# A change to a kernel

A Trainium2 kernel in raw Bass. Each change is traced through the code before it is run; then its result is given, and at the end why.

## The inputs

From the reference program:

~~~python
D_MODEL = 1024
BATCH = 1
SEQ = 512
DEPTH = 2
GRID_W = 64
N_MIXERS = 2
NA_HEADS = 16
NA_HEAD_DIM = D_MODEL // NA_HEADS
NA_KH = 8
NA_KW = 16
DA_HEADS = 8
DA_HEAD_DIM = D_MODEL // (2 * DA_HEADS)
Q_BLOCK = 128
T5_BUCKETS = 32
T5_MAX_DIST = 128
D_FF = 2816
CONV_WIDTH = 3
PLE_DIM = 256
N_NORMS = 5
N_A_LAYERS = (DEPTH + 1) // 2
N_B_LAYERS = DEPTH // 2
EPS = 1e-6
DEPTH_2 = 1
CHUNK = 64
HEAD_DIM = 64
N_MIX_HEADS = D_MODEL // HEAD_DIM
MLA_HEADS = N_MIX_HEADS // 4
RWKV_HEADS = (N_MIX_HEADS - MLA_HEADS) // 2
GDN_HEADS = N_MIX_HEADS - MLA_HEADS - RWKV_HEADS
RWKV_WIDTH = RWKV_HEADS * HEAD_DIM
MLA_WIDTH = MLA_HEADS * HEAD_DIM
GDN_WIDTH = GDN_HEADS * HEAD_DIM
MIX_WIDTH = RWKV_WIDTH + MLA_WIDTH + GDN_WIDTH
RWKV_DECAY_LORA = 64
RWKV_ICLR_LORA = 64
RWKV_GATE_LORA = 128
RWKV_GN_EPS = 64e-5
MLA_NOPE_DIM = 64
MLA_ROPE_DIM = 32
MLA_QK_DIM = MLA_NOPE_DIM + MLA_ROPE_DIM
MLA_V_DIM = HEAD_DIM
MLA_Q_LORA = 256
MLA_KV_LORA = 128
ROPE_BASE = 10000.0
def setup_inputs(seed=0):
    out = dict(first_inputs(seed))
    for name, value in second_inputs(seed + 1).items():
        if name != "x":
            out[name + "_2"] = value
    return out
def setup_inputs(seed=0):
    import zlib
    import numpy as np
    out = dict(_drawn_inputs(seed))
    spreads = {}
    factors = {'t5_table': 3.665,
     'ffn_conv_b': 3.503,
     'rwkv_w2_2': 8.0,
     'rwkv_a0_2': 8.0,
     'rwkv_k_k_2': 2.976,
     'rwkv_k_a_2': 2.774,
     'rwkv_gn_g_2': 8.0,
     'rwkv_gn_b_2': 53.357,
     'mla_q_norm_g_2': 8.0,
     'mla_w_uq_2': 2.777,
     'mla_kv_norm_g_2': 8.0,
     'mla_q_qk_g_2': 8.0,
     'mla_k_qk_g_2': 8.0,
     'gdn_o_norm_g_2': 7.171,
     'ln_ffn_g_2': 4.636,
     'rwkv_r_k_2': 2.807}
    for name, (base, spread) in spreads.items():
        noise = np.random.default_rng([zlib.crc32(name.encode()), seed]).standard_normal(out[name].shape)
        drawn = base * np.exp(spread * noise) if base else spread * noise
        out[name] = jnp.asarray(drawn.astype(out[name].dtype))
    for name, factor in factors.items():
        out[name] = (out[name] * factor).astype(out[name].dtype)
    return out
~~~

## The kernel

This version passes the check below. Parts that the changes do not touch are left out, as marked.

~~~python
import math
from contextlib import ExitStack
import numpy as np
import concourse.bass as bass
from concourse import mybir
F32 = mybir.dt.float32
F32R = mybir.dt.float32r
I32 = mybir.dt.int32
ALU = mybir.AluOpType
ACT = mybir.ActivationFunctionType
AX = mybir.AxisListType
LN_EXP = "natural_log_exp_and_others"
P = 128
S = 512
# ... lines 15 to 18 left out
NA_HEADS, NA_KH, NA_KW = 16, 8, 16
QC = 16
NB = GRID_W // QC
KC = 32
KEY_BASE = [min(max(QC * b - NA_KW // 2, 0), GRID_W - KC) for b in range(NB)]
BIAS_W = 48
# ... lines 25 to 34 left out
MIX_T = 3
MLA_HEADS, MLA_QK, MLA_NOPE, MLA_ROPE = 4, 96, 64, 32
GN_EPS = 64e-5
IN_T = 27
# ... lines 39 to 46 left out
def _params():
    at = 0
    for name, n in ([(f"g{i}{j}", DT) for i in range(2) for j in range(5)]
                    + [(f"cw{i}{j}", FT) for i in range(2) for j in range(3)] + [(f"cb{i}", FT) for i in range(2)]
                    + [("q_scale", 3 * DT), ("subln", 1), ("ln_mix", DT), ("ln_ffn", DT), ("mu", 11), ("w0", MIX_T), ("a0", MIX_T),
# ... lines 52 to 124 left out
class Program:
# ... lines 126 to 138 left out
    def c(self, name, rows=slice(0, P)):
        at, n = CONSTS[name]
        return self.const[rows, at:at + n]
    def p(self, name, j=0, rows=slice(0, P)):
        return self.par[rows, PARAMS[name] + j:PARAMS[name] + j + 1]
# ... lines 144 to 157 left out
class Stage:
# ... lines 159 to 176 left out
    def ps(self, name, shape):
        return self.ctx.enter_context(self.k.nc.psum_tensor(f"{self.name}_{name}", shape, F32))
class Splitter:
    def __init__(self, k, st, rhs_tiles, rhs_slots=None):
# ... lines 181 to 187 left out
    def round_chunk(self, act, turn, c):
# ... lines 189 to 192 left out
        act.activation(self.w_hi[:, c % 2, :], k.ring[:, g % RING, :], ACT.Copy).then_inc(self.w_rounded, 1)
# ... lines 194 to 198 left out
    def round_rhs(self, act, src, slot):
        act.activation(self.r_hi[:, slot, :], src, ACT.Copy).then_inc(self.rhs_rounded, 1)
# ... lines 201 to 204 left out
    def multiply(self, pe, psum, c, block, rhs_slot, start, stop):
        cols = slice(block * P, block * P + P)
# ... lines 207 to 231 left out
class Front:
    def __init__(self, k, st, splitter, rhs=None, pre=None, post=None, post_summed=False):
        self.k, self.s, self.rhs, self.pre, self.post, self.post_summed = k, splitter, rhs, pre, post, post_summed
        self.own_squares = 0 if post_summed or not post else DT
        if pre:
            self.ms = st.ps("ms", [P, 2, S])
# ... lines 238 to 244 left out
    def scalar(self, act):
        k, s = self.k, self.s
        if self.pre:
            act.preload_act_table_set(LN_EXP)
        s.round_chunk(act, 0, 0)
        if self.post:
# ... lines 251 to 254 left out
            act.activation(k.rstd[:, :], self.ms[:, 0, :], ACT.Ln, scale=1.0 / D, bias=k.eps[:, 0:1]).then_inc(self.lned, 1)
            act.wait_ge(self.lned, 1)
            act.activation(self.r1[:, :], k.rstd[:, :], ACT.Exp, scale=-0.5).then_inc(self.r1_done, 1)
        for j in range(DT):
            if self.pre:
                if self.post:
                    act.wait_ge(self.added, j + 1)
                act.activation(s.r_hi[:, j, :], k.X[:, j, :], ACT.Copy, scale=k.p(self.pre, j)).then_inc(s.rhs_rounded, 1)
# ... lines 263 to 267 left out
    def scalar_rstd(self, act):
        k = self.k
        if self.pre:
# ... lines 271 to 274 left out
            act.activation(k.rstd[:, :], self.ms[:, 1, :], ACT.Ln, scale=1.0 / D, bias=k.eps[:, 0:1]).then_inc(self.lned, 1)
# ... lines 276 to 359 left out
def project(k, name, n_tiles, rhs, evacuation, pre=None, post=None, post_summed=False):
    with Stage(k, name) as st:
        sp_ = Splitter(k, st, DT)
        front = Front(k, st, sp_, rhs, pre, post, post_summed)
        acc = st.ps("acc", [P, 4, S])
# ... lines 365 to 414 left out
def accumulate(k, name, n_blocks, rhs, dst=None):
    with Stage(k, name) as st:
        sp_ = Splitter(k, st, n_blocks, 2)
        acc = st.ps("acc", [P, DT, S])
        tile_done = st.sem("tile_done")
        g0 = k.g
        with k.nc.Block() as block:
# ... lines 422 to 462 left out
            def _(act):
# ... lines 464 to 471 left out
                if dst is not None:
                    for o in range(1, DT, 2):
                        wait_tile(act, o)
                        act.activation(dst[:, o, :], acc[:, o, :], ACT.Copy)
# ... lines 476 to 485 left out
def copied_out(k, dst):
    def evacuation(st, acc, tile_done, bank_free):
        squared, gathered = st.sem("squared"), st.sem("gathered")
        def scalar(act, turn, j):
            tile_done(act, turn, j)
            act.activation(k.H[:, turn * 4 + j, :], acc[:, j % 4, :], ACT.Square).then_inc(squared, 1)
            act.activation(dst[:, turn * 4 + j, :], acc[:, j % 4, :], ACT.Copy).then_inc(bank_free, 1)
# ... lines 493 to 508 left out
def ffn_in_out(k, layer, mid):
    cw = [PARAMS[f"cw{layer}{j}"] for j in range(3)]
    cb = PARAMS[f"cb{layer}"]
    def evacuation(st, acc, tile_done, bank_free):
# ... lines 513 to 520 left out
        def vector(dve, turn, j):
            f, b = j // 2, j // 2 % 2
            def col(at):
# ... lines 524 to 532 left out
            dve.tensor_scalar(conv[:, b, :], gate[:, b, 1:S + 1], col(cw[1]), col(cb), ALU.mult, ALU.add).then_inc(step, 1)
            for side, at in ((0, 0), (1, 2)):
                dve.wait_ge(step, turn * 6 + (3 * f + 2 + side))
                dve.scalar_tensor_tensor(out=conv[:, b, :], in0=gate[:, b, at:at + S], scalar=col(cw[at]),
# ... lines 537 to 551 left out
def neighborhood(k, qkv, out):
    KEYS = GRID_H * KC
    with Stage(k, "na") as st:
# ... lines 555 to 558 left out
        bias = st.sb("bias", [P, 2, NB, KEYS])
# ... lines 560 to 565 left out
        s_ps = st.ps("s_ps", [P, 2, NB, KEYS])
        t_ps = st.ps("t_ps", [P, 2 * NB, P])
        o_ps = st.ps("o_ps", [P, NB, 64])
        ot_ps = st.ps("ot_ps", [P, NB, P])
# ... lines 570 to 576 left out
        def turn_out(act, pair):
            act.activation(out[:, pair, :].rearrange("p (r b c) -> p b r c", b=NB, c=QC),
                           ot_ps[:, :, :].rearrange("p b (r c) -> p b r c", c=QC), ACT.Copy).then_inc(ot_out, 1)
        with k.nc.Block() as block:
# ... lines 581 to 587 left out
            def _(pool):
                mask = k.c("na_mask").rearrange("p (b j) -> p b j", b=NB)
                for h in range(NA_HEADS):
# ... lines 591 to 599 left out
                    for b in range(NB):
                        at = KEY_BASE[b] - QC * b + BIAS_W - KC
                        ins = pool.tensor_tensor(bias[:, h % 2, b, :].rearrange("p (i j) -> p i j", j=KC),
# ... lines 603 to 606 left out
            def _(pe):
# ... lines 608 to 615 left out
                for h in range(NA_HEADS + 3):
                    if h < NA_HEADS:
                        rows = slice(64 * (h % 2), 64 * (h % 2) + 64)
# ... lines 619 to 621 left out
                        for b in range(NB):
                            mm = pe.matmul(s_ps[:, h % 2, b, :], qg[rows, h // 2 % 2, b, :],
                                           grid(8 + h // 2, rows, slice(KEY_BASE[b], KEY_BASE[b] + KC)),
# ... lines 625 to 655 left out
            def _(act):
                for n in range(NB * 2 * 2):
                    b, half, quad = n // 4, n // 2 % 2, n % 2
                    act.wait_ge(v_turned, n + 1)
                    act.activation(vt[:, b, half, 512 * quad:512 * quad + 512],
                                   t_ps[:, (n % 2) * 4:(n % 2) * 4 + 4, :].rearrange("p a b -> p (a b)"),
                                   ACT.Copy).then_inc(v_out, 1)
                for h in range(NA_HEADS + 1):
                    g = h - 1
                    if g >= 0:
# ... lines 666 to 668 left out
                        act.activation(et[:, g % 2, :, :], t_ps[:, :, :], ACT.Copy).then_inc(et_out, 1)
                    if h < NA_HEADS:
                        act.wait_ge(maxed, h + 1)
                        for b in range(NB):
                            act.activation(e[:, h % 2, b, :], e[:, h % 2, b, :], ACT.Exp, bias=nmax[:, h % 2, b:b + 1],
# ... lines 674 to 680 left out
            def _(dve):
# ... lines 682 to 690 left out
                for h in range(NA_HEADS + 2):
# ... lines 692 to 697 left out
                    if h < NA_HEADS:
# ... lines 699 to 702 left out
                        dve.tensor_tensor(e[:, h % 2, :, :], s_ps[:, h % 2, :, :], bias[:, h % 2, :, :],
# ... lines 704 to 715 left out
def differential(k, qkv, out):
    W = 896
    NBLK = DA_HEADS * TT
    with Stage(k, "da") as st:
# ... lines 720 to 738 left out
        s_ps = st.ps("s_ps", [P, 2, 2, S])
        t_ps = st.ps("t_ps", [P, TT, P])
        o_ps = st.ps("o_ps", [P, 2, S])
        m_ps = st.ps("m_ps", [P, S])
# ... lines 743 to 750 left out
        with k.nc.Block() as block:
# ... lines 752 to 764 left out
            def _(pe):
                pe.wait_ge(loaded, 32)
                for half in range(2):
                    pe.matmul(o_ps[0:DA_HEADS, half, :], table[:, :], k.c("onehot", slice(0, T5_BUCKETS))[:, 512 * half:512 * half + 512],
# ... lines 769 to 783 left out
                for n in range(NBLK + 3):
                    if n < NBLK:
# ... lines 786 to 788 left out
                        for m in range(2):
                            rows = slice(64 * m, 64 * m + 64)
# ... lines 791 to 875 left out
            def _(act):
                act.preload_act_table_set(LN_EXP)
                act.wait_ge(prep, 2)
                act.activation(lexp[:, :], lsum[:, :], ACT.Exp).then_inc(lam_exped, 1)
                for half in range(2):
                    act.wait_ge(t5_ps, half + 1)
                    act.activation(t5[:, 512 * half:512 * half + 512], o_ps[0:DA_HEADS, half, :], ACT.Copy).then_inc(t5_out, 1)
                for n in range(2 * TT):
                    act.wait_ge(v_turned, n + 1)
                    act.activation(vt[:, n // 2, 512 * (n % 2):512 * (n % 2) + 512],
                                   t_ps[:, :, :].rearrange("p a b -> p (a b)"), ACT.Copy).then_inc(v_out, 1)
                def flip_copy(h, half):
# ... lines 888 to 890 left out
                    act.activation(rel[:, h % 2, half * W // 2:(half + 1) * W // 2], m_ps[:, 0:W // 2], ACT.Copy).then_inc(flip_out, 1)
                flip_copy(0, 0)
                flip_copy(0, 1)
                def head_out(h):
# ... lines 895 to 897 left out
                    act.activation(out[:, h, :], o_ps[:, h % 2, :], ACT.Copy).then_inc(o_out, 1)
                    act.wait_ge(o_out, h + 1)
                    act.activation(sq[:, h % 2, :], out[:, h, :], ACT.Square).then_inc(squared, 1)
                def mean_out(h):
# ... lines 902 to 904 left out
                    act.activation(ms[:, h % 4, :], m_ps[:, :], ACT.Copy, scale=1.0 / P).then_inc(ms_out, 1)
                def rsqrt(group):
                    act.wait_ge(ms_out, 4 * group + 4)
                    act.activation(ms[:, :, :], ms[:, :, :], ACT.Ln, bias=k.eps[:, 0:1]).then_inc(lned, 1)
                    act.wait_ge(lned, group + 1)
                    act.activation(ms[:, :, :], ms[:, :, :], ACT.Exp, scale=-0.5).then_inc(rs_done, 1)
                for n in range(NBLK + 3):
# ... lines 912 to 917 left out
                    if 0 <= g < NBLK:
# ... lines 919 to 921 left out
                        act.activation(wt[:, g % 2, :, :], t_ps[:, :, :], ACT.Copy).then_inc(wt_out, 1)
                    g = n - 1
                    if 0 <= g < NBLK:
                        act.wait_ge(inverted, 2 * g + 1)
                        act.activation(e[:, g % 2, 0, :], e[:, g % 2, 0, :], ACT.Copy, scale=inv[:, g % 2, 0:1]).then_inc(half_scaled, 1)
                    if n < NBLK:
                        act.wait_ge(maxed, n + 1)
                        for m in range(2):
                            act.activation(e[:, n % 2, m, :], e[:, n % 2, m, :], ACT.Exp, bias=nmax[:, n % 2, m:m + 1],
# ... lines 931 to 940 left out
def embedding_gate(k, layer, m):
    with Stage(k, f"ple{layer}") as st:
# ... lines 943 to 948 left out
        acc = st.ps("acc", [P, 4, S])
# ... lines 950 to 952 left out
        with k.nc.Block() as block:
# ... lines 954 to 972 left out
                for f in range(DT):
                    pe.wait_ge(scaled, f + 5) if f < 4 else pe.wait_ge(prod_done, f - 3)
                    c = DT + f // 4
                    pe.wait_ge(k.chunk_split, g0 + c + 1)
                    for b in range(PLE_T):
                        mm = sp_.multiply(pe, acc[:, f % 4, :], c, (f % 4) * PLE_T + b, DT + b, b == 0, b == PLE_T - 1)
                    mm.then_inc(proj_done if f % 4 < 3 else k.chunk_done, 1)
            def proj_wait(eng, f):
                if f % 4 < 3:
                    eng.wait_ge(proj_done, 3 * (f // 4) + f % 4 + 1)
                else:
                    eng.wait_ge(k.chunk_done, g0 + DT + f // 4 + 1)
            @block.vector
            def _(dve):
                front.vector(dve)
                for f in range(DT):
                    sp_.split_chunk(dve, 0, f + 2)
                    if f == 0:
                        front.vector_rstd(dve)
                        for b in range(PLE_T):
                            sp_.split_rhs(dve, pt[:, b, :], DT + b, DT + b + 1)
                    dve.wait_ge(k.chunk_done, g0 + f + 1)
                    if f >= 2:
                        dve.wait_ge(gated, f - 1)
                    dve.tensor_tensor(pre[:, f % 2, :], acc[:, f % 4, :], k.rstd[:, :], ALU.mult).then_inc(scaled, 1)
                for f in range(DT):
                    proj_wait(dve, f)
                    dve.wait_ge(gated, f + 1)
                    if f >= 2:
                        dve.wait_ge(added, f - 1)
                    dve.tensor_tensor(prod[:, f % 2, :], acc[:, f % 4, :], gate[:, f, :], ALU.mult).then_inc(prod_done, 1)
            @block.scalar
            def _(act):
                front.scalar(act)
                for f in range(DT):
                    sp_.round_chunk(act, 0, f + 2)
                    if f == 0:
                        front.scalar_rstd(act)
                        act.wait_ge(loaded, 16)
                        for b in range(PLE_T):
                            sp_.round_rhs(act, pt[:, b, :], DT + b)
                    act.wait_ge(scaled, f + 1)
                    act.activation(gate[:, f, :], pre[:, f % 2, :], ACT.Sigmoid).then_inc(gated, 1)
            @block.gpsimd
            def _(pool):
                front.gpsimd(pool)
                for f in range(DT):
                    pool.wait_ge(prod_done, f + 1)
                    pool.tensor_tensor(k.X[:, f, :], k.X[:, f, :], prod[:, f % 2, :], ALU.add).then_inc(added, 1)
        k.g += DT + 2
def layer(k, i):
    with ExitStack() as ctx:
        qkv = ctx.enter_context(k.nc.sbuf_tensor(f"qkv{i}", [P, 3 * DT, S], F32))
        project(k, f"qkv{i}", 3 * DT, None, scaled_out(k, qkv, "q_scale"), pre=f"g{i}0")
        (differential if i else neighborhood)(k, qkv, k.H)
    with ExitStack() as ctx:
        m = ctx.enter_context(k.nc.sbuf_tensor(f"m{i}", [P, DT, S], F32))
        project(k, f"wo{i}", DT, k.H, copied_out(k, m))
        with ExitStack() as inner:
            mid = inner.enter_context(k.nc.sbuf_tensor(f"mid{i}", [P, FT, S], F32))
            project(k, f"fin{i}", 2 * FT, None, ffn_in_out(k, i, mid), pre=f"g{i}2", post=(m, f"g{i}1"), post_summed=True)
            accumulate(k, f"fout{i}", FT, mid, m)
        embedding_gate(k, i, m)
R_R, R_K, R_V, R_WA, R_G = 0, 3, 6, 9, 10
M_Q, M_KV = 11, 13
G_Q, G_K, G_V, G_GATE, MISC = 14, 17, 20, 23, 26
ROOT_E = math.exp(-0.5)
def rwkv_features(k, pi, kr, bi, ki, pc):
    with Stage(k, "rw") as st:
        zt = st.sb("zt", [P, 3, S])
        def z(t, rows=slice(0, P), at=slice(0, S)):
            return k.H[rows, t, at] if t < DT else zt[rows, t - DT, at]
        def tiles(x):
            return x.rearrange("p (t s) -> p t s", s=P)
        def kk(i):
            return kr[:, i, :, 0, :]
        lora = st.sb("lora", [P, 3, 384])
        omm = st.sb("omm", [P, 11])
        omka = st.sb("omka", [P, MIX_T])
        tw = st.sb("tw", [P, S])
# ... lines 1053 to 1059 stand in the diff
             "squared", "ss_done", "ln_done", "rn_done", "rk_done", "bs_done", "chain", "tile_done", "copied"))
        order = [9, 10, 3, 4, 5, 0, 1, 2, 6, 7, 8]
        mu = PARAMS["mu"]
        with k.nc.Block() as block:
            @block.sync
            def _(sp):
                sp.dma_start(lora[:, :, :], k.dram["lora"]).then_inc(loaded, 16)
            @block.tensor
            def _(pe):
                pe.wait_ge(loaded, 16)
                pe.wait_ge(tw_done, 1)
# ... lines 1071 to 1081 stand in the diff
                    pe.wait_ge(rk_done, i + 1)
                    pe.matmul(bs_ps[:, :], k.c("heads"), cw[:, i % 2, :], start=True, stop=True).then_inc(bs_done, 1)
            @block.scalar
            def _(act):
                act.wait_ge(prep, 1)
                for n, t in enumerate(order):
                    act.activation(z(t), pi[:, t, :], ACT.Copy, scale=omm[:, t:t + 1]).then_inc(zt_done, 1)
# ... lines 1089 to 1101 stand in the diff
                        act.wait_ge(tile_done, i - 1)
                    act.wait_ge(kk0_done, i + 1)
                    act.activation(tiles(sq[:, b, :]), kk(i), ACT.Square).then_inc(squared, 1)
                    act.wait_ge(ss_done, i + 1)
                    act.activation(sq[:, b, :], ss_ps[:, :], ACT.Ln, bias=k.eps[:, 0:1]).then_inc(ln_done, 1)
                    act.wait_ge(ln_done, i + 1)
                    act.activation(sq[:, b, :], sq[:, b, :], ACT.Exp, scale=-0.5).then_inc(rn_done, 1)
                    act.wait_ge(cum, 2 * i + 2)
                    act.activation(ew[:, b, :], cw[:, b, :], ACT.Exp).then_inc(exps, 1)
                    act.activation(en[:, b, :], cw[:, b, :], ACT.Exp, scale=-1.0).then_inc(exps, 1)
                    act.activation(ld[i], ld[i], ACT.Exp).then_inc(exps, 1)
                    act.activation(pi[:, R_V + i, :], z(R_V + i), ACT.Copy).then_inc(copied, 1)
            @block.vector
            def _(dve):
                link = linker(dve, chain)
                dve.tensor_scalar(omm[:, :], k.par[:, mu:mu + 11], -1.0, 1.0, ALU.mult, ALU.add).then_inc(prep, 1)
                link(dve.tensor_scalar(omka[:, :], k.par[:, PARAMS["k_a"]:PARAMS["k_a"] + MIX_T], -1.0, 1.0, ALU.mult, ALU.add))
                for n, t in enumerate(order):
                    dve.wait_ge(zt_done, n + 1)
# ... lines 1121 to 1127 stand in the diff
                    dve.tensor_scalar(kk(i), tiles(z(R_K + i)), k.p("k_k", i), None, ALU.mult).then_inc(kk0_done, 1)
                    dve.wait_ge(gates, 3 * i + 3)
                    link(dve.tensor_scalar(ld[i], ld[i], -ROOT_E, None, ALU.mult))
                    dve.tensor_tensor_scan(cw[:, b, :], k.c("restart"), ld[i], 0.0, ALU.mult, ALU.add).then_inc(cum, 1)
                    dve.wait_ge(cum, 2 * i + 1)
# ... lines 1133 to 1138 stand in the diff
                    dve.wait_ge(exps, 3 * i + 3)
                    dve.scalar_tensor_tensor(out=cw[:, b, :], in0=z(R_R + i), scalar=k.p("r_k", i),
                                             in1=ki[:, i, :], op0=ALU.mult, op1=ALU.mult).then_inc(rk_done, 1)
                    link(dve.tensor_tensor(kr[:, i, :, 0, :], kk(i), tiles(ld[i]), ALU.mult))
                    link(dve.tensor_tensor(kr[:, i, :, 1, :], tiles(z(R_R + i)), tiles(ew[:, b, :]), ALU.mult))
                    link(dve.tensor_tensor(bi[:, i, :], bi[:, i, :], en[:, b, :], ALU.mult))
                    link(dve.tensor_tensor(ki[:, i, :], ki[:, i, :], en[:, b, :], ALU.mult))
# ... lines 1146 to 1151 stand in the diff
        cv8 = st.sb("cv8", [P, S])
        def cv(t, at=slice(0, S)):
            return k.H[:, t, at] if t < DT else cv8[:, at]
        hr = slice(64, 70)
        x, ax, sp_, gl = (st.sb(n, [P, S]) for n in ("x", "ax", "sp_", "gl"))
        ea = st.sb("ea", [P, 2])
        sq = st.sb("sq", [P, 2, S])
        sqs = [sq[:, 0, :], sq[:, 1, :], ax[:, :]]
        ss_ps = st.ps("ss_ps", [P, 2, S])
        bb_ps = st.ps("bb_ps", [P, 2, S])
        c_ps = st.ps("c_ps", [P, S])
        (c0, conv_done, silued, squared, ss_done, ln_done, rn_done, normed, chain, beta_done, x_done, e_done, l_done,
         gc_done, gl_done, rows_done, bb_done, bb_used, cols_ps, achain) = (st.sem(n) for n in (
             "c0", "conv_done", "silued", "squared", "ss_done", "ln_done", "rn_done", "normed", "chain", "beta_done",
             "x_done", "e_done", "l_done", "gc_done", "gl_done", "rows_done", "bb_done", "bb_used", "cols_ps", "achain"))
        with k.nc.Block() as block:
            @block.scalar
            def _(act):
                for t in range(9):
                    act.activation(cv(t), pi[:, G_Q + t, :], ACT.Copy, scale=k.p("gc3", t)).then_inc(c0, 1)
                act.activation(rows[hr, 1, :], pi[32:38, MISC, :], ACT.Sigmoid).then_inc(beta_done, 1)
                act.activation(ea[hr, 0:1], k.p("a_log", 0, hr), ACT.Exp).then_inc(beta_done, 1)
                act.wait_ge(x_done, 2)
                act.activation(sp_[hr, :], ax[hr, :], ACT.Exp).then_inc(e_done, 1)
                act.wait_ge(e_done, 1)
                act.activation(sp_[hr, :], sp_[hr, :], ACT.Ln, bias=1.0).then_inc(l_done, 1)
                act.wait_ge(gl_done, 1)
                act.activation(rows[hr, 2, :], rows[hr, 0, :], ACT.Exp).then_inc(rows_done, 1)
                act.activation(rows[hr, 3, :], gl[hr, :], ACT.Exp).then_inc(rows_done, 1)
                def silu(t):
                    act.wait_ge(conv_done, 3 * t + 3)
                    act.activation(pi[:, G_Q + t, :], cv(t), ACT.Silu).then_inc(silued, 1)
                def square(n):
                    act.wait_ge(silued, n + 1)
                    if n >= 3:
                        act.wait_ge(normed, n - 2)
                    act.activation(sqs[n % 3], pi[:, G_Q + n, :], ACT.Square).then_inc(squared, 1)
                for t in range(6):
                    silu(t)
                act.preload_act_table_set(LN_EXP)
                square(0)
                for n in range(6):
                    if n < 5:
                        square(n + 1)
                    act.wait_ge(ss_done, n + 1)
                    act.activation(sqs[n % 3], ss_ps[:, n % 2, :], ACT.Ln, bias=k.eps[:, 0:1]).then_inc(ln_done, 1)
                    act.wait_ge(ln_done, n + 1)
                    act.activation(sqs[n % 3], sqs[n % 3], ACT.Exp, scale=-0.5).then_inc(rn_done, 1)
                for t in range(6, 9):
                    silu(t)
            @block.tensor
            def _(pe):
                pe.wait_ge(rows_done, 2)
                pe.wait_ge(beta_done, 2)
                pe.wait_ge(gc_done, 1)
                for kind in range(4):
                    for t in range(TT):
                        at = (kind * TT + t) * 6
                        mm = pe.matmul(c_ps[:, at:at + 6], rows[hr, kind, t * P:t * P + P], k.c("ident", hr)[:, 64:70],
                                       start=True, stop=True)
                mm.then_inc(cols_ps, 1)
                for n in range(6):
                    pe.wait_ge(squared, n + 1)
                    if n >= 2:
                        pe.wait_ge(ln_done, n - 1)
                    pe.matmul(ss_ps[:, n % 2, :], k.c("heads"), sqs[n % 3], start=True, stop=True).then_inc(ss_done, 1)
                for i in range(MIX_T):
                    sel = k.c("pair_sel", hr)[:, i * P:i * P + P]
                    for j, kind in enumerate((1, 2)):
                        if i >= 1:
                            pe.wait_ge(bb_used, 3 * i if j else 3 * i - 2)
                        pe.matmul(bb_ps[:, j, :], sel, rows[hr, kind, :], start=True, stop=True).then_inc(bb_done, 1)
            @block.vector
            def _(dve):
                link = linker(dve, chain)
                dve.tensor_scalar(x[hr, :], pi[hr, MISC, :], k.p("dt", 0, hr), None, ALU.add).then_inc(x_done, 1)
                dve.wait_ge(x_done, 1)
                dve.scalar_tensor_tensor(out=ax[hr, :], in0=x[hr, :], scalar=-1.0, in1=x[hr, :], op0=ALU.mult,
                                         op1=ALU.min).then_inc(x_done, 1)
                def conv(t):
                    dve.wait_ge(c0, t + 1)
                    for n, lag in enumerate((1, 2, 3)):
                        dve.scalar_tensor_tensor(out=cv(t, slice(lag, S)), in0=pi[:, G_Q + t, 0:S - lag], scalar=k.p(f"gc{3 - lag}", t),
                                                 in1=cv(t, slice(lag, S)), op0=ALU.mult, op1=ALU.add).then_inc(conv_done, 1)
# ... lines 1236 to 1253 left out
                for n in range(6):
# ... lines 1255 to 1257 left out
                    if n < 3:
                        dve.scalar_tensor_tensor(out=kb[:, n, :, 1, :], in0=pi[:, G_Q + n, :].rearrange("p (t s) -> p t s", s=P),
                                                 scalar=0.125, in1=sqs[n % 3].rearrange("p (t s) -> p t s", s=P),
                                                 op0=ALU.mult, op1=ALU.mult).then_inc(normed, 1)
                    else:
                        dve.tensor_tensor(pi[:, G_Q + n, :], pi[:, G_Q + n, :], sqs[n % 3], ALU.mult).then_inc(normed, 1)
                dve.wait_ge(normed, 6)
                for i in range(MIX_T):
                    dve.wait_ge(bb_done, 2 * i + 2)
                    dve.tensor_tensor(kb[:, i, :, 0, :], pi[:, G_K + i, :].rearrange("p (t s) -> p t s", s=P),
# ... lines 1268 to 1272 left out
def chunk_operators(k, name, b, kr, ki, v, rd, scratch, mt, n0, qt, y0, delta=None, pc=None):
    U8 = 2 * TT
    with Stage(k, name) as st:
# ... lines 1276 to 1285 left out
        ps = st.ps("ps", [P, 8, S])
# ... lines 1287 to 1293 left out
        def units(bank):
            return ps[:, bank, :].rearrange("p (t s) -> p t s", s=P)
# ... lines 1296 to 1303 left out
        with k.nc.Block() as block:
            @block.tensor
            def _(pe):
                for i in range(MIX_T):
# ... lines 1308 to 1317 left out
                    if delta:
                        for h in range(2):
                            pe.matmul(ps[:, 6 + h, :], k.c("row_sel", slice(64, 70))[:, (2 * i + h) * P:(2 * i + h + 1) * P],
                                      rows[64:70, 0, :], start=True, stop=True).then_inc(s["row_ps"], 1)
                    for h in range(2):
                        r = slice(64 * h, 64 * h + 64)
# ... lines 1324 to 1328 left out
                    for h in range(2):
                        r = slice(64 * h, 64 * h + 64)
# ... lines 1331 to 1335 left out
                        for t in range(TT):
                            mm = pe.matmul(ps[:, banks[t // 2], (t % 2) * 256:(t % 2) * 256 + 256], b[r, i, t * P:t * P + P],
                                           kr[r, i, t, :, :].rearrange("p a s -> p (a s)"), start=True, stop=True)
                        mm.then_inc(s["ar_ps"], 1)
                    if not delta:
                        for h in range(2):
                            r = slice(64 * h, 64 * h + 64)
# ... lines 1343 to 1347 left out
                            for t in range(TT):
                                mm = pe.matmul(ps[:, banks[t // 2], (t % 2) * 256:(t % 2) * 256 + 256], ki[r, i, t * P:t * P + P],
# ... lines 1350 to 1353 left out
                        for u in range(U8):
                            h, t = divmod(u, TT)
                            mm = pe.matmul(ps[:, 6, u * 64:u * 64 + 64], XT[:, u, :], v_tok[:, t, 64 * h:64 * h + 64],
# ... lines 1357 to 1404 left out
                    for c in range(2):
                        r = slice(64 * c, 64 * c + 64)
                        for u in range(U8):
                            h, t = divmod(u, TT)
                            mm = pe.matmul(ps[64 * h:64 * h + 64, 2 + c, t * 64:t * 64 + 64], M[r, u, 0:64],
                                           b_tok[r, t, 64 * h:64 * h + 64], start=True, stop=True)
                        mm.then_inc(s["mt_ps"], 1)
                    for c in range(2):
                        r = slice(64 * c, 64 * c + 64)
                        for u in range(U8):
                            h, t = divmod(u, TT)
                            o = ps[64 * h:64 * h + 64, 4 + c, t * 64:t * 64 + 64]
# ... lines 1417 to 1421 left out
            def _(act):
                for i in range(MIX_T):
                    previous_pair(act, i)
                    if not delta:
                        for n, dst in enumerate((b_tok, v_tok, ki_tok)):
                            act.wait_ge(s["turned"], NTR * i + n + 1)
                            act.activation(dst[:, :, :], units(n), ACT.Copy).then_inc(s["tok_out"], 1)
                        act.wait_ge(s["turned"], NTR * i + 4)
                        act.activation(kx[:, :, 0:64].rearrange("p (h t) d -> p t h d", h=2),
                                       units(3).rearrange("p t (h d) -> p t h d", h=2), ACT.Copy).then_inc(s["tok_out"], 1)
                    else:
                        for h in range(2):
                            c = slice(TT * h, TT * h + TT)
# ... lines 1435 to 1437 left out
                    if not delta:
                        act.wait_ge(s["x1_ps"], i + 1)
                        act.activation(kx[:, :, 64:128], ps[:, 6, :].rearrange("p (u d) -> p u d", d=64), ACT.Copy).then_inc(s["x1_out"], 1)
                    for lv in range(LV):
                        n = LV * i + lv
                        for h in range(2):
# ... lines 1444 to 1448 left out
                            act.activation(XT[:, TT * h:TT * h + TT, :], units(h), ACT.Copy).then_inc(s["xt_out"], 1)
                    for h in range(2):
                        act.wait_ge(s["wu_ps"], 2 * i + h + 1)
                        c = slice(TT * h, TT * h + TT)
                        if delta:
                            act.activation(M[:, c, 64:128], units(6 + h)[:, :, 64:128], ACT.Copy).then_inc(s["chain"], 1)
                            act.activation(M[:, c, 0:64], units(6 + h)[:, :, 0:64], ACT.Copy, scale=-1.0).then_inc(s["wu_out"], 1)
                        else:
                            act.activation(M[:, c, :], units(6 + h), ACT.Copy, scale=-1.0).then_inc(s["wu_out"], 1)
                    act.wait_ge(s["y_ps"], i + 1)
                    act.activation(y0[:, i, :], ps[:, 1, :], ACT.Copy).then_inc(s["y_out"], 1)
            @block.gpsimd
            def _(pool):
                for i in range(MIX_T):
                    previous_pair(pool, i)
                    if delta:
                        for h in range(2):
                            c = slice(TT * h, TT * h + TT)
# ... lines 1467 to 1478 left out
            def _(dve):
# ... lines 1480 to 1483 left out
                for i in range(MIX_T):
                    previous_pair(dve, i)
                    if delta:
                        for h in range(2):
                            dve.wait_ge(s["row_ps"], 2 * i + h + 1)
                            for t in range(TT):
                                col = cols[:, t * 6 + 2 * i + h:t * 6 + 2 * i + h + 1]
                                u = TT * h + t
                                dve.tensor_scalar(dec[:, u, :], units(6 + h)[:, t, :], col, 0.0, ALU.subtract, ALU.max).then_inc(s["dif"], 1)
                                dve.tensor_scalar(dect[:, u, :], units(6 + h)[:, t, :], col, 0.0, ALU.subtract, ALU.min).then_inc(s["dif"], 1)
# ... lines 1494 to 1510 left out
                    for h in range(2):
                        banks = ((6, 8), (0, 2))[h]
                        c = slice(TT * h, TT * h + TT)
                        dve.wait_ge(s["ar_ps"], 2 * i + h + 1)
                        ar = ps[:, banks[0]:banks[1], :].rearrange("p a (t k s) -> p (a t) k s", t=2, k=2)
# ... lines 1516 to 1526 left out
                    if not delta:
                        for h in range(2):
                            banks = ((2, 4), (4, 6))[h]
                            c = slice(TT * h, TT * h + TT)
                            dve.wait_ge(s["akr_ps"], 2 * i + h + 1)
                            ar = ps[:, banks[0]:banks[1], :].rearrange("p a (t k s) -> p (a t) k s", t=2, k=2)
                            dve.tensor_tensor(XT[:, c, :], ar[:, :, 0, :], over(k.c("strict_up")), ALU.mult).then_inc(s["akr_out"], 1)
                            dve.tensor_tensor(ark[:, c, :], ar[:, :, 1, :], over(k.c("incl_up")), ALU.mult).then_inc(s["akr_out"], 1)
                    for h in range(2):
                        c = slice(TT * h, TT * h + TT)
# ... lines 1537 to 1541 left out
                    for lv in range(LV):
                        n = LV * i + lv
                        for h in range(2):
                            c = slice(TT * h, TT * h + TT)
# ... lines 1546 to 1556 left out
                    for c in range(2):
# ... lines 1558 to 1563 left out
                        dve.tensor_tensor(mt[:, i, c:NCH:2, :], ps[:, 2 + c, 0:256].rearrange("p (t d) -> p t d", d=64), add, ALU.add).then_inc(s["mt_out"], 1)
                    for c in range(2):
                        dve.wait_ge(s["n_ps"], 2 * i + c + 1)
                        src = ps[:, 4 + c, 0:256].rearrange("p (t d) -> p t d", d=64)
# ... lines 1568 to 1572 left out
def recurrence(k, mt, n0, pc, qt, y0):
    NP = 2 * MIX_T
    with Stage(k, "rec") as st:
        state = st.sb("state", [P, NCH, NP, CHUNK])
        ys = st.sb("ys", [P, NP, S])
        s_ps = st.ps("s_ps", [P, 2, S])
        y_ps = st.ps("y_ps", [P, 2, 2, S])
# ... lines 1580 to 1582 left out
        with k.nc.Block() as block:
            @block.tensor
            def _(pe):
                for c in range(NCH):
                    pe.wait_ge(ready, 2 * c + 2)
                    for h in range(2):
                        r = slice(64 * h, 64 * h + 64)
# ... lines 1590 to 1595 left out
                    for h in range(2):
                        r = slice(64 * h, 64 * h + 64)
# ... lines 1598 to 1602 left out
            def _(dve):
                for h in range(2):
                    dve.memset(state[64 * h:64 * h + 64, 0, :, :], 0.0).then_inc(ready, 1)
                for c in range(NCH - 1):
                    for h in range(2):
                        r = slice(64 * h, 64 * h + 64)
# ... lines 1609 to 1612 left out
                    for h in range(2):
                        r = slice(64 * h, 64 * h + 64)
# ... lines 1615 to 1621 left out
            def _(act):
                for c in range(NCH):
                    for h in range(2):
                        r = slice(64 * h, 64 * h + 64)
                        act.wait_ge(y_done, 2 * c + h + 1)
                        act.activation(ys[r, :, c * CHUNK:c * CHUNK + CHUNK],
                                       y_ps[r, c % 2, h, 0:W].rearrange("p (n d) -> p n d", d=CHUNK), ACT.Copy).then_inc(y_out, 1)
# ... lines 1629 to 1633 left out
def mixer_ends(k, pi, y):
    with Stage(k, "fin") as st:
# ... lines 1636 to 1639 left out
        m_ps, v_ps = st.ps("m_ps", [P, MIX_T, S]), st.ps("v_ps", [P, 5, S])
        mean_done, d_done, squared, var_done, ln_done, rs_done, chain, o_done, out_done, silued = (st.sem(n) for n in (
            "mean_done", "d_done", "squared", "var_done", "ln_done", "rs_done", "chain", "o_done", "out_done", "silued"))
        order = [3, 4, 5, 0, 1, 2]
        with k.nc.Block() as block:
            @block.tensor
            def _(pe):
                for n in range(MIX_T):
                    pe.matmul(m_ps[:, n, :], k.c("heads"), y[n], start=True, stop=True).then_inc(mean_done, 1)
                for q, n in enumerate(order):
# ... lines 1650 to 1654 left out
            def _(act):
                for n in order[:MIX_T]:
                    act.activation(sq[:, n, :], y[n], ACT.Square).then_inc(squared, 1)
                for j in range(MIX_T):
                    act.activation(sgate[:, j, :], pi[:, G_GATE + j, :], ACT.Silu).then_inc(silued, 1)
                for n in order[MIX_T:]:
                    act.wait_ge(d_done, n + 1)
                    act.activation(sq[:, n, :], d[:, n, :], ACT.Square).then_inc(squared, 1)
                act.preload_act_table_set(LN_EXP)
                for q in range(NP + 1):
                    if q < NP:
                        n = order[q]
                        eps = 1 if n < MIX_T else 0
                        act.wait_ge(var_done, q + 1)
                        act.activation(sq[:, n, :], v_ps[:, q % 5, :], ACT.Ln, scale=1.0 / 64, bias=k.eps[:, eps:eps + 1]).then_inc(ln_done, 1)
                    if q:
                        n = order[q - 1]
# ... lines 1672 to 1674 left out
            def _(dve):
# ... lines 1676 to 1680 left out
                for q, n in enumerate(order):
                    dve.wait_ge(rs_done, q + 1)
                    if n < MIX_T:
                        link(dve.scalar_tensor_tensor(out=o[:, n, :], in0=d[:, n, :], scalar=k.p("gn_g", n), in1=sq[:, n, :],
                                                      op0=ALU.mult, op1=ALU.mult))
                        dve.scalar_tensor_tensor(out=o[:, n, :], in0=o[:, n, :], scalar=k.p("gn_b", n), in1=pi[:, R_K + n, :],
# ... lines 1687 to 1691 left out
                dve.tensor_tensor(k.H[:, order[-1], :], o[:, order[-1], :], pi[:, R_R + order[-1], :], ALU.mult).then_inc(out_done, 1)
            @block.gpsimd
            def _(pool):
                pool.wait_ge(silued, MIX_T)
                for q, n in enumerate(order[:-1]):
                    pool.wait_ge(o_done, q + 1)
                    if n < MIX_T:
                        pool.tensor_tensor(k.H[:, n, :], o[:, n, :], pi[:, R_R + n, :], ALU.mult).then_inc(out_done, 1)
                    else:
                        pool.tensor_tensor(k.H[:, 2 + n, :], o[:, n, :], sgate[:, n - MIX_T, :], ALU.mult).then_inc(out_done, 1)
TWO_PI = 2 * math.pi
# ... lines 1703 to 1706 left out
PI_BELOW = float(np.nextafter(np.float32(math.pi), np.float32(0)))
def latent(k, pi):
    with Stage(k, "mla") as st:
# ... lines 1710 to 1724 left out
        a_ps = st.ps("a_ps", [P, 2, S])
        s_ps = st.ps("s_ps", [P, 2, S])
        t_ps = st.ps("t_ps", [P, TT, P])
        o_ps = st.ps("o_ps", [P, 2, S])
# ... lines 1729 to 1732 left out
        q96 = slice(0, MLA_QK)
        rr = slice(MLA_NOPE, MLA_QK)
        NB_ = MLA_HEADS * TT
        with k.nc.Block() as block:
# ... lines 1737 to 1742 left out
            def _(pe):
# ... lines 1744 to 1787 left out
                for n in range(NB_ + 3):
# ... lines 1789 to 1804 left out
                    if g >= 0:
                        h, i = divmod(g, TT)
                        pe.wait_ge(s["et_out"], g + 1)
                        hr = slice(64 * (h % 2), 64 * (h % 2) + 64)
# ... lines 1809 to 1813 left out
            def _(act):
                act.preload_act_table_set(LN_EXP)
                for j in range(3):
                    act.activation(sq[:, j, :], pi[:, M_Q + j, :], ACT.Square).then_inc(s["squared"], 1)
                for j, n in enumerate((256, 128)):
                    act.wait_ge(s["sum_done"], j + 1)
                    act.activation(rs[:, j, :], a_ps[:, j, :], ACT.Ln, scale=1.0 / n, bias=k.eps[:, 0:1]).then_inc(s["ln_done"], 1)
# ... lines 1821 to 1826 left out
                act.preload_act_table_set(LN_EXP)
# ... lines 1828 to 1836 left out
                for n in range(8):
# ... lines 1838 to 1840 left out
                    act.activation(sq[q96, n % 3, :], s_ps[q96, n % 2, :], ACT.Ln, scale=1.0 / MLA_QK, bias=k.eps[q96, 0:1]).then_inc(s["qln"], 1)
                    act.wait_ge(s["qln"], n + 1)
                    act.activation(sq[q96, n % 3, :], sq[q96, n % 3, :], ACT.Exp, scale=-0.5).then_inc(s["qrs"], 1)
                    if n < TT:
                        act.wait_ge(s["v_turned"], n + 1)
                        act.activation(vt[:, n, :], t_ps[:, 0:2, :].rearrange("p a b -> p (a b)"), ACT.Copy).then_inc(s["vt_out"], 1)
                def head_out(pair):
                    act.wait_ge(s["weighed"], 2 * TT * (pair + 1))
                    act.activation(k.H[:, 3 + pair, :], o_ps[:, pair, :], ACT.Copy).then_inc(s["o_out"], 1)
                for n in range(NB_ + 2):
                    g = n - 2
                    if g >= 0:
# ... lines 1853 to 1856 left out
                        act.activation(et[:, g % 2, 0:i + 1, :], t_ps[:, 0:i + 1, :], ACT.Copy).then_inc(s["et_out"], 1)
                    if n < NB_:
                        h, i = divmod(n, TT)
                        act.wait_ge(s["maxed"], n + 1)
                        act.activation(e[:, n % 3, 0:P * (i + 1)], e[:, n % 3, 0:P * (i + 1)], ACT.Exp, bias=nmax[:, n % 3:n % 3 + 1],
# ... lines 1862 to 1866 left out
            def _(pool):
                for n in range(4, 8):
                    pool.tensor_copy(qk[rr, n, :], pi[0:32, MISC, :]).then_inc(s["key_rope"], 1)
# ... lines 1870 to 1874 left out
            def _(dve):
                link = linker(dve, s["inverted"])
                for j in range(3):
                    dve.tensor_scalar(cg[:, j, :], pi[:, M_Q + j, :], k.p("q_norm", j) if j < 2 else k.p("kv_norm"), None,
# ... lines 1879 to 1891 left out
                for n in range(10):
                    dve.wait_ge(s["up_ps"], n + 1)
                    rows = q96 if n < 4 else slice(0, 64) if n < 8 else slice(0, P)
# ... lines 1895 to 1950 left out
def hybrid(k):
    with ExitStack() as ctx:
        def sb(name, shape):
            return ctx.enter_context(k.nc.sbuf_tensor(name, shape, F32))
        pi = sb("pi", [P, IN_T, S])
        project(k, "in2", IN_T, None, scaled_out(k, pi), pre="ln_mix")
        with ExitStack() as ctx2:
# ... lines 1958 to 1961 left out
            bi = sb2("bi", [P, MIX_T, S])
            kr = sb2("kr", [P, MIX_T, TT, 2, P])
            a, b = slice(0, MIX_T), slice(MIX_T, 2 * MIX_T)
            with ExitStack() as ctx3:
                ki = sb2("ki", [P, MIX_T, S], ctx3)
                rwkv_features(k, pi, kr, bi, ki, pc[:, a, :])
                v = pi[:, R_V:R_V + MIX_T, :]
                chunk_operators(k, "rwc", bi, kr, ki, v, kr, k.H, mt[:, a], n0[:, a], bi, v, pc=pc[:, a, :])
            with ExitStack() as ctx3:
# ... lines 1971 to 1974 left out
                delta_features(k, pi, kr, qd, rows, cols, el)
                gk, gv = pi[:, G_K:G_K + MIX_T, :], pi[:, G_V:G_V + MIX_T, :]
# ... lines 1977 to 1983 left out
            recurrence(k, mt, n0, pc, [bi[:, i, :] for i in range(MIX_T)] + [gk[:, i, :] for i in range(MIX_T)], y)
        mixer_ends(k, pi, y)
        latent(k, pi)
# ... lines 1987 to 1991 left out
def build(nc, dram, stop=99):
    with ExitStack() as ctx:
        k = Program(nc, ctx, dram)
        k.eps = k.sb("eps", [P, 4])
        with Stage(k, "eps") as st:
            with nc.Block() as block:
                @block.vector
                def _(dve):
                    for j, v in enumerate((EPS, GN_EPS, -math.pi / 2, 0.0)):
# ... lines 2001 to 2017 left out
def lay_out(i):
# ... lines 2019 to 2053 left out
    for name, a in (("ln_mix", "ln_mix_g"), ("ln_ffn", "ln_ffn_g"), ("mu", "rwkv_mu"), ("w0", "rwkv_w0"), ("a0", "rwkv_a0"),
# ... lines 2055 to 2068 left out
    col = np.arange(BIAS_W)[None, None, :] - (q % QC)[:, None, None] + NA_KW - 1
    na_rel = rpb[:, row, col].reshape(NA_HEADS, P, GRID_H * BIAS_W)
    lora = np.zeros((P, 3, 384), np.float32)
    lora[0:64, 0] = i["rwkv_w2_2"][0]
    lora[64:128, 1] = i["rwkv_a2_2"][0]
    lora[:, 2] = i["rwkv_g2_2"][0]
    ukv = i["mla_w_ukv_2"][0].reshape(P, MLA_HEADS, 2, 64)
    return {
        "xT": i["x"][0].T, "pT": i["p"][:, 0].transpose(0, 2, 1), "weights": weights, "params": params,
        "consts": constants(), "window_bias": na_rel, "t5_table": i["t5_table"], "da_lambda": i["da_lambda"][0],
        "lora": lora, "w_uq": i["mla_w_uq_2"][0].reshape(2, P, 384).transpose(1, 0, 2), "w_ukv": ukv.transpose(0, 2, 1, 3).reshape(P, 512),
# ... lines 2080 to 2093 left out
~~~

## The check

Each version is built for the chip and then run in the instruction-level simulator with its race detector on. The run must end, and the outputs must be finite and agree with the reference within bounds. A version can fail by a data race, a semaphore race, a deadlock, NaN or inf, wrong values, a read of memory that it has not written, or a refusal by the build. The simulator fills memory that was never written with NaN and refuses most reads of bytes that still belong to an earlier tile.

## Change 1, to the kernel above

~~~diff
--- before.py
+++ after.py
@@ -1053,7 +1053,8 @@
         sg = st.sb("sg", [P, S])
         ld2, cw, ew, en, sq = (st.sb(n, [P, 2, S]) for n in ("ld", "cw", "ew", "en", "sq"))
         ld = [ld2[:, 0, :], ld2[:, 1, :], sg[:, :]]
-        lw_ps, la_ps, lg_ps, ss_ps, bs_ps = (st.ps(n, [P, S]) for n in ("lw_ps", "la_ps", "lg_ps", "ss_ps", "bs_ps"))
+        lora_ps = st.ps("lora_ps", [P, 2, 3, S])
+        ss_ps, bs_ps = (st.ps(n, [P, S]) for n in ("ss_ps", "bs_ps"))
         (loaded, prep, zt_done, z_done, tw_done, sg_done, lora_done, gates, cum, exps, kk0_done, squared, ss_done, ln_done,
          rn_done, rk_done, bs_done, chain, tile_done, copied) = (st.sem(n) for n in (
              "loaded", "prep", "zt_done", "z_done", "tw_done", "sg_done", "lora_done", "gates", "cum", "exps", "kk0_done",
@@ -1071,11 +1072,12 @@
                 pe.wait_ge(sg_done, 1)
                 for i in range(MIX_T):
                     col = slice(i * P, i * P + P)
-                    if i >= 1:
-                        pe.wait_ge(gates, 3 * i)
-                    pe.matmul(lw_ps[:, :], lora[0:64, 0, col], tw[0:64, :], start=True, stop=True).then_inc(lora_done, 1)
-                    pe.matmul(la_ps[:, :], lora[64:128, 1, col], z(R_WA, slice(64, 128)), start=True, stop=True).then_inc(lora_done, 1)
-                    pe.matmul(lg_ps[:, :], lora[:, 2, col], sg[:, :], start=True, stop=True).then_inc(lora_done, 1)
+                    if i >= 2:
+                        pe.wait_ge(gates, 3 * (i - 1))
+                    lw_ps, la_ps, lg_ps = (lora_ps[:, i % 2, j, :] for j in range(3))
+                    pe.matmul(lw_ps, lora[0:64, 0, col], tw[0:64, :], start=True, stop=True).then_inc(lora_done, 1)
+                    pe.matmul(la_ps, lora[64:128, 1, col], z(R_WA, slice(64, 128)), start=True, stop=True).then_inc(lora_done, 1)
+                    pe.matmul(lg_ps, lora[:, 2, col], sg[:, :], start=True, stop=True).then_inc(lora_done, 1)
                 for i in range(MIX_T):
                     pe.wait_ge(squared, i + 1)
                     pe.matmul(ss_ps[:, :], k.c("heads"), sq[:, i % 2, :], start=True, stop=True).then_inc(ss_done, 1)
@@ -1089,13 +1091,15 @@
                 act.wait_ge(z_done, 2)
                 act.activation(tw[0:64, :], z(R_WA, slice(0, 64)), ACT.Tanh).then_inc(tw_done, 1)
                 act.activation(sg[:, :], z(R_G), ACT.Sigmoid).then_inc(sg_done, 1)
+                for i in range(MIX_T):
+                    lw_ps, la_ps, lg_ps = (lora_ps[:, i % 2, j, :] for j in range(3))
+                    act.wait_ge(lora_done, 3 * i + 3)
+                    act.activation(ld[i], lw_ps, ACT.Sigmoid, bias=k.p("w0", i)).then_inc(gates, 1)
+                    act.activation(bi[:, i, :], la_ps, ACT.Sigmoid, bias=k.p("a0", i)).then_inc(gates, 1)
+                    act.wait_ge(z_done, order.index(R_R + i) + 1)
+                    act.activation(pi[:, R_R + i, :], lg_ps, ACT.Copy).then_inc(gates, 1)
+                act.preload_act_table_set(LN_EXP)
                 act.wait_ge(z_done, 11)
-                for i in range(MIX_T):
-                    act.wait_ge(lora_done, 3 * i + 3)
-                    act.activation(ld[i], lw_ps[:, :], ACT.Sigmoid, bias=k.p("w0", i)).then_inc(gates, 1)
-                    act.activation(bi[:, i, :], la_ps[:, :], ACT.Sigmoid, bias=k.p("a0", i)).then_inc(gates, 1)
-                    act.activation(pi[:, R_R + i, :], lg_ps[:, :], ACT.Copy).then_inc(gates, 1)
-                act.preload_act_table_set(LN_EXP)
                 for i in range(MIX_T):
                     b = i % 2
                     if i >= 2:
@@ -1121,7 +1125,7 @@
                     dve.scalar_tensor_tensor(out=z(t, at=slice(1, S)), in0=pi[:, t, 0:S - 1], scalar=k.p("mu", t),
                                              in1=z(t, at=slice(1, S)), op0=ALU.mult, op1=ALU.add).then_inc(z_done, 1)
                 dve.wait_ge(z_done, 11)
-                for i in range(MIX_T):
+                def decays(i):
                     b = i % 2
                     if i >= 2:
                         dve.wait_ge(tile_done, i - 1)
@@ -1133,6 +1137,8 @@
                     dve.tensor_tensor(ld[i], cw[:, b, :], ld[i], ALU.subtract).then_inc(cum, 1)
                     link(dve.tensor_scalar(ki[:, i, :], bi[:, i, :], k.p("k_a", i), omka[:, i:i + 1], ALU.mult, ALU.add))
                     link(dve.tensor_tensor(ki[:, i, :], ki[:, i, :], z(R_K + i), ALU.mult))
+                def factors(i):
+                    b = i % 2
                     dve.wait_ge(rn_done, i + 1)
                     link(dve.tensor_tensor(kk(i), kk(i), tiles(sq[:, b, :]), ALU.mult))
                     link(dve.tensor_tensor(tiles(bi[:, i, :]), tiles(bi[:, i, :]), kk(i), ALU.mult))
@@ -1146,6 +1152,13 @@
                     link(dve.tensor_copy(pc[:, i, :], ew[:, b, CHUNK - 1:S:CHUNK]))
                     dve.wait_ge(bs_done, i + 1)
                     dve.tensor_tensor(pi[:, R_K + i, :], bs_ps[:, :], z(R_V + i), ALU.mult).then_inc(tile_done, 1)
+                decays(0)
+                for i in range(MIX_T):
+                    if i + 1 < 2:
+                        decays(i + 1)
+                    factors(i)
+                    if 2 <= i + 2 < MIX_T:
+                        decays(i + 2)
                 dve.wait_ge(tile_done, MIX_T)
 def delta_features(k, pi, kb, qd, rows, cols, el):
     with Stage(k, "gd") as st:
~~~

### Trace

1. The hunks in order.
 - PSUM: `lw_ps`, `la_ps` and `lg_ps` of one bank each become `lora_ps` [P, 2, 3, S]; `ss_ps` and `bs_ps` stay.
 - TensorE: the wait on `gates` moves from i >= 1 to i >= 2 with value 3*(i-1); outputs go to slot i % 2.
 - ScalarE: the gate loop and the table preload move ahead of `wait_ge(z_done, 11)`; a wait `order.index(R_R + i) + 1` is added before the write of `pi[:, R_R + i, :]`.
 - VectorE: the loop body is split into `decays(i)` and `factors(i)`, and a new driver calls them. Touched are, among others, kr, ki, bi, ld, cw, sq, ew, en, and the semaphores cum, kk0_done, rk_done and tile_done.

2. PSUM space and operands. `lora_ps` holds 2*3*512*4 = 12288 bytes per partition, six banks. `ss_ps` and `bs_ps` add two, which makes 8 of 8. Could a tensor outside the stage hold a bank? `chunk_operators` allocates `[P, 8, S]` in its own stage inside the same `hybrid`, so nothing outside holds one. Each `lora_ps[:, slot, j, :]` is 2048 bytes at a multiple of 2048, one whole bank, so each matmul stays within the one-bank limit. Integer indices leave a [P, S] operand. The generators over j see `i` of the enclosing loop. No printed line after the edit uses an old name without binding it: TensorE and ScalarE both bind the three names in their loops, and VectorE uses none of them.

3. TensorE reuse of slots.
 - i=0: banks 0-2 of the tensor, no wait; lora_done goes to 3.
 - i=1: banks 3-5, no wait; lora_done goes to 6.
 - i=2: slot 0 again, after `pe.wait_ge(gates, 3)`.
 Can gates reach 3 with slot 0 still being read? ScalarE alone increments gates, three times per i, each on the reading activation, and its queue is strict FIFO. Value 3 therefore covers the lw, la and lg reads of i=0.
 Can ScalarE read a bank that TensorE is writing? It waits `lora_done >= 3*i+3`. At i=0 the only later writes allowed are to slot 1, which is other banks. At i=1 it reads slot 1 while i=2 writes slot 0. No bank is shared. The matmuls with rows 0:64 and 64:128 are different row tiles, but they write different banks (j=0 and j=1).

4. ScalarE moved loop. The write of `ld[2]` is a write of `sg`, which the lg matmuls read. At i=2 the wait is lora_done 9, so all nine matmuls have finished. `tw` and z(R_WA) are not rewritten.
 Does the early write of `pi[:, R_R + i, :]` overrun the shift? The VectorE shift reads `pi[:, t, 0:S - 1]` and increments z_done once per tile of order. R_R+0, 1, 2 are tiles 0, 1, 2 at positions 5, 6, 7, so the waits are 6, 7, 8. Value 6 comes with the shift of tile 0, and it waited for that tile's zt_done, hence ScalarE's own read is over as well. Exact for all three.
 `bi[:, i, :]`, `ld[0]` and `ld[1]` have no earlier reader in this stage. The moved activations are Sigmoid and Copy, and the preload still precedes Ln and Exp. The writes of `pi[:, R_V + i, :]` in the second loop remain behind z_done 11.

5. Could the earlier gates create a cycle? The eleven `z(t)` activations precede them on ScalarE. The shift loop on VectorE needs only zt_done. TensorE needs the load (`loaded` 16), tw_done, sg_done, and gates 3 at i=2. ScalarE at i=0 needs lora_done 3 and z_done 6. All of these are reached without the moved wait.

6. VectorE driver by hand: `decays(0)`; i=0: 1 < 2, so `decays(1)`, `factors(0)`, and 2 <= 2 < 3, so `decays(2)`; i=1: `factors(1)`, 3 < 3 fails; i=2: `factors(2)`. The sequence is d0 d1 f0 d2 f1 f2, each once. Counts: cum 1,2 | 3,4 | 5,6 and kk0_done 1, 2, 3, still in index order. tile_done is 1, 2, 3 from f0, f1, f2.

7. Liveness of that order. d2 waits `tile_done >= 1`, which f0 before it gives. f0 needs rn_done 1 (ScalarE: kk0_done 1, ss_done 1, ln_done 1), exps 3 (cum 2) and bs_done 1. TensorE i=0 does ss, then waits rk_done 1, which f0 gives before bs_done. ScalarE i=1 needs kk0_done 2 and cum 4 from d1, and ss_done 2 from TensorE i=1, which comes after bs of 0. ScalarE i=2 needs tile_done 1, kk0_done 3 and cum 6, all from before f1. f1 needs only index 1 results, and f2 needs ScalarE i=2. TensorE i=2's ss waits for rk_done 2 from f1, which does not depend on it. No cycle.

8. Buffer reuse under the interleaving.
 - d1 writes kk(1), ld[1], cw[1], ki[1]; f0 uses index 0 and b=0 only. Disjoint.
 - d2 writes cw[0]. Its readers are VectorE's own ld subtraction in d0 (cum 2, which the producer of exps 3 waited), ScalarE ew/en of 0 (exps 3, waited in f0) and TensorE bs of 0 (bs_done 1, waited in f0), and then tile_done 1 is waited. Closed.
 - d2 scales ld[2] = `sg` after gates 9, when lora_done has already reached 9.
 - ScalarE i=2 rewrites sq[0] and ew[0], en[0] after tile_done 1. All f0 reads come before that increment in VectorE's FIFO, and most are linked.
 - f1 reads sq[1], cw[1], ew[1], en[1] while ScalarE i=2 writes slot 0. There is no third use of slot 1.

9. Same-engine reads after writes across the split. The ld subtraction carries cum and is read next on VectorE only after exps, whose producer waited cum. The last write of `ki[:, i, :]` in decays is passed to `link`, and factors reads it later. The body of `linker` is left out; its calls are kept on the same instructions. kk(i) from decays is read in factors after rn_done, which follows kk0_done. bi from ScalarE is covered by gates. The scan output is waited with `cum, 2*i + 1`.

10. `ss_ps` and `bs_ps`. TensorE's ss of i=1 waits squared 2, which ScalarE issues after waiting ln_done 1, so the Ln read is over. The bs matmul of 1 waits rk_done 2 from f1, and between f0's bs_ps read and f1 stands d2's wait on tile_done 1. For bs of 2 against f1's read, rk_done 3 comes from an instruction behind that read in VectorE's FIFO. f2's linked operations also lie between, and the DRAIN page rule makes the next op start only when the pipe has emptied. The read is complete before that increment.

11. Weighing. No new operand breaks a rule, the counts match, and values are computed by the same operations in the same dependence order. The riskiest new access is the early ScalarE write to `pi[:, R_R + i, :]`, closed by `act.wait_ge(z_done, order.index(R_R + i) + 1)`. Next is d2's rewrite of cw[0], closed by `dve.wait_ge(tile_done, i - 1)`. The forecast is that the version passes, with a small remainder for the unseen `linker` body.

Verdict before the run: it passes the check (chance of passing: 92 in 100).

### Result

The version passed the check.

## Why change 1 passed

A near version failed with a data race:

~~~text
RaceCondition: Single-core race (core 0)
WRITE(pi) without proper synchronization with prior op READ(pi) which is DVE instruction #1060, but this WRITE is only synchronized with DVE instructions through #1056.
Prior Instruction I-9303 : DVE TensorScalarPtr wait:S[rw_zt_done]>=6 out=[dt.float32@H_set+1:[[4096, 128], [1, 511]]] in=[dt.float32@pi_set:[[13824, 128], [1, 511]], dt.float32@par_set+297:[[373, 128], [1, 1]], dt.float32@H_set+1:[[4096, 128], [1, 511]]] op0=AluOpType.mult reverse0=False op1=AluOpType.add reverse1=False apply_transpose=False is_tensor_scalar_addr=False is_scalar_tensor_tensor=True is_tensor_tensor_scan=False negate_second_output=False  update:S[rw_z_done]++1
[cut]
~~~

From that version to this one:

~~~diff
--- before.py
+++ after.py
@@ -1097,4 +1097,5 @@
                     act.activation(ld[i], lw_ps, ACT.Sigmoid, bias=k.p("w0", i)).then_inc(gates, 1)
                     act.activation(bi[:, i, :], la_ps, ACT.Sigmoid, bias=k.p("a0", i)).then_inc(gates, 1)
+                    act.wait_ge(z_done, order.index(R_R + i) + 1)
                     act.activation(pi[:, R_R + i, :], lg_ps, ACT.Copy).then_inc(gates, 1)
                 act.preload_act_table_set(LN_EXP)
~~~

The gate loop now runs before `act.wait_ge(z_done, 11)`, which in the kernel before the change kept ScalarE from overwriting `pi` tiles that VectorE still had to read. `pi[:, R_R + i, :]` is both the destination of the `lg_ps` copy and the source `pi[:, t, 0:S - 1]` of the shift.

What keeps the passing version right is `act.wait_ge(z_done, order.index(R_R + i) + 1)`. Tiles 0, 1 and 2 stand at positions 5, 6 and 7 of `order`, so it waits for 6, 7 and 8. VectorE alone increments `z_done` there, once per shift and in `order`.

The near version lacks only that line. ScalarE's remaining wait on the shifts is `act.wait_ge(z_done, 2)`. The message agrees: the WRITE of `pi` is synchronized through DVE #1056, and the READ is #1060, four instructions later. Its `wait:S[rw_zt_done]>=6` marks it as the shift n=5, t=0, so #1056 is the shift n=1. The writer is not named before the cut; it is likely the Copy at i=0.

The deciding rule comes from a skill page, and the message fits it: engines run independently and only semaphores order them.

On a chip. No chip run of this version is shown, and a pass in the simulator leaves that open.

The trace in hindsight. The forecast was right, and step 4 decided it with waits 6, 7, 8.
Step 10 is false: "the DRAIN page rule makes the next op start only when the pipe has emptied". The page adds that an op not held starts earlier, and that DRAIN does not make a same-engine read-after-write safe. The ordering there rests on VectorE's FIFO and `rk_done` 3.
Step 8 is false in "f1 reads sq[1], cw[1]": the printed `factors` writes `cw[:, b, :]`, and TensorE reads it.
Step 7 leaves out `ss_done` 3 among ScalarE's needs at i=2. It comes after `rk_done` 2 of f1, and there is still no cycle.
Steps 9 and 10 lean partly on the unseen `linker`. The pass settles that doubt for the checker only.

To carry over. When a loop is moved ahead of a full-count wait, list each buffer it overwrites in place and check that a remaining wait covers that tile's last read on the other engine, counted by its position in the issue order.
